# A change to a kernel

A Trainium2 kernel in raw Bass. Each change is traced through the code before it is run; then its result is given, and at the end why.

## The inputs

From the reference program:

~~~python
D_MODEL = 1024
BATCH = 1
SEQ = 512
DEPTH = 1
DEC_BATCH = 1
DEC_SEQ = 256
PAST_LEN = 128
SSM_EXPAND = 2
D_INNER = SSM_EXPAND * D_MODEL
SSM_HEAD_DIM = 64
SSM_HEADS = D_INNER // SSM_HEAD_DIM
SSM_GROUPS = 8
HEADS_PER_GROUP = SSM_HEADS // SSM_GROUPS
D_STATE = 128
CONV_K = 5
CHUNK = 128
CONV_CH = D_INNER + 2 * SSM_GROUPS * D_STATE
DT_MIN = 1e-3
DT_MAX = 1e-1
POOL_WIDTH = D_MODEL
POOL_WINDOWS = (2, 4, 8, 16)
POOL_GROUPS = len(POOL_WINDOWS)
POOL_GROUP_DIM = POOL_WIDTH // POOL_GROUPS
N_EXPERTS = 16
CAPACITY_FACTOR = 2
EXPERT_FF = 2816
EPS = 1e-6
IN_COLS = D_INNER + CONV_CH + 2 * SSM_HEADS + POOL_WIDTH + 2 * D_MODEL
kernel_name = "hybrid_ssd_pool_ec_encoder"
~~~

The reference program's inputs, by name, type and shape:

~~~text
x_prompt: float32 [1, 512, 1024]
x_sample: float32 [1, 256, 1024]
norm_mix_w: float32 [1, 1024]
w_in: float32 [1, 1024, 9280]
conv_w: float32 [1, 5, 4096]
conv_b: float32 [1, 4096]
dt_bias_f: float32 [1, 32]
dt_bias_b: float32 [1, 32]
a_log_f: float32 [1, 32]
a_log_b: float32 [1, 32]
d_skip: float32 [1, 32]
ssm_norm_w: float32 [1, 2048]
w_ssm_out: float32 [1, 2048, 1024]
w_pool: float32 [1, 4, 256, 256]
pool_scale: float32 [1, 1024]
w_o: float32 [1, 1024, 1024]
norm_ffn_w: float32 [1, 1024]
w_router: float32 [1, 1024, 16]
w_gate: float32 [1, 16, 1024, 2816]
w_up: float32 [1, 16, 1024, 2816]
w_down: float32 [1, 16, 2816, 1024]
norm_final_w: float32 [1024]
~~~

## The kernel

This version passes the check below. Parts that the changes do not touch are left out, as marked.

~~~python
from contextlib import ExitStack
import concourse.bass as bass
from concourse import mybir
F32 = mybir.dt.float32
F32R = mybir.dt.float32r
I32 = mybir.dt.int32
U32 = mybir.dt.uint32
ALU = mybir.AluOpType
ACT = mybir.ActivationFunctionType
AX_X = mybir.AxisListType.X
P = 128
D = 1024
KD = D // P
SEQS = (512, 256)
T = sum(SEQS)
NT = T // P
NTP = SEQS[0] // P
# ... lines 18 to 23 left out
CONV_IN = 2 + SEQS[0] + 4 + SEQS[1] + 2
# ... lines 25 to 28 left out
POOL_AT = (PB, PB + SEQS[0] + PB)
POOL_IN = PB + SEQS[0] + PB + SEQS[1] + PB
# ... lines 31 to 35 left out
E = 16
CAPS = tuple(2 * s // E for s in SEQS)
# ... lines 38 to 40 left out
UNITS = (2,) * 11
NU = len(UNITS)
RAW = 3
# ... lines 44 to 46 left out
UW = UT * P * (2 * KD + KD)
EPS = 1e-6
# ... lines 49 to 59 left out
def three(a_hi, a_lo, b_hi, b_lo):
    return (a_hi, b_hi), (a_hi, b_lo), (a_lo, b_hi)
def per_head(ap):
    return ap.unsqueeze(2).to_broadcast([P, H, HD])
class Steps:
    def __init__(self, eng, sem, base=0):
        self.eng, self.sem, self.base, self.n = eng, sem, base, 0
    def __call__(self, ins):
        ins.then_inc(self.sem, 1)
        self.n += 1
        self.eng.wait_ge(self.sem, self.base + self.n)
class Alloc:
    def __init__(self, nc, ctx, held=None, cleared=()):
        self.nc, self.ctx, self.held, self.cleared = nc, ctx, held or ctx, list(cleared)
    def sb(self, name, shape, dt=F32):
        return self.ctx.enter_context(self.nc.sbuf_tensor(name, shape, dt))
# ... lines 76 to 79 left out
    def sems(self, *names):
        return [self.sem(n) for n in names]
def load_unit(sp, A, raw, s_raw, e, u):
# ... lines 83 to 86 left out
    sp.dma_start(raw[:, slot, 0:w], src).then_inc(s_raw[slot], 16)
def mixer(nc, block, signals, A, cst, acs, ys, us, gx, h2, xa, prob, idx, held, e_raw, s_eraw):
    with ExitStack() as ctx:
        a = Alloc(nc, ctx, signals)
        ident, tri_f, tri_b, ones, neg_half = cst
        h_hi, h_lo, edge, pscale, nw, fo, raw, wx_hi, wx_lo = held
        with ExitStack() as scan:
            b = Alloc(nc, scan)
            room = b.sb("room", [P, 4 * 2 * POOL_IN])
            wz_hi, wz_lo = (b.sb(n, [P, 2, KD * P], F32R) for n in ("wz_hi", "wz_lo"))
            head_tab = b.sb("head_tab", [P, G, 5, NT, 2 * H])
            conv_tab = b.sb("conv_tab", [P, G, 4 * (TAPS + 1)])
# ... lines 99 to 105 stand in the diff
                ssq_x = e.sb("ssq_x", [P, NT])
                rstd_x = e.sb("rstd_x", [P, NT])
                bias = e.sb("bias", [P, NH])
                alog = e.sb("alog", [P, NH])
                ea = e.sb("ea", [P, NH])
                v, r, ex, z, q, p, dt, dA, acum, tot = (e.sb(f"h_{n}", [P, NT, NH])
                                                        for n in ("v", "r", "e", "z", "q", "p", "dt", "dA", "acum", "tot"))
# ... lines 113 to 129 left out
        with ExitStack() as proj:
            up_a = Alloc(nc, proj)
            gt = up_a.sb("g_tab", [P, 2, 3, T])
            y_hi, y_lo = [None] * G, [None] * G
            y_hi[G - 1], y_lo[G - 1], y_hi[G - 2] = (up_a.sb(n, [P, 2, T], F32R) for n in ("y_hi7", "y_lo7", "y_hi6"))
            pool_room = up_a.sb("pool_room", [P, 1216])
            y_lo[G - 2] = up_a.sb("y_lo6", [P, 2, T], F32R)
            for g in range(G - 2):
                y_hi[g], y_lo[g] = (up_a.sb(f"{n}{g}", [P, 2, T], F32R) for n in ("y_hi", "y_lo"))
        rows_t = a.sb("rows", [P, KD * T])
        hhT = a.sb("hhT", [P, 2, KD, P])
        sq = a.sb("sq2", [P, D])
        wo_raw4 = a.sb("wo_raw4", [P, 1, D])
# ... lines 143 to 145 left out
        a.sb("rest", [P, (4864 - 4 * D - 4 * KD * E - 32 * 5) // 4])
        wo_hi_t, wo_lo_t = (a.sb(n, [P, KD - 2, D], F32R) for n in ("wo_hi", "wo_lo"))
        nffn = a.sb("nffn", [P, D])
        wo_raw57 = a.sb("wo_raw57", [P, 3, D])
        pblk = a.sb("pblk", [P, NT - NTP, ROWS])
        pt, left = (a.sb(n, [ROWS, SEQS[0]]) for n in ("pt", "left"))
# ... lines 152 to 155 left out
        wo_raw23 = a.sb("wo_raw23", [P, 2, D])
        wo_raw = [None, None, wo_raw23[:, 0], wo_raw23[:, 1], wo_raw4[:, 0], *(wo_raw57[:, i] for i in range(3))]
        wo_hi, wo_lo = ([w[:, 0], w[:, 1], *(t[:, k] for k in range(KD - 2))]
                        for w, t in ((wx_hi, wo_hi_t), (wx_lo, wo_lo_t)))
        xin, x2, hh = (rows_t[:, i * 2 * D:(i + 1) * 2 * D].rearrange("p (s n) -> p s n", s=2) for i in range(3))
# ... lines 161 to 167 left out
        pooled = [room[:, (2 + i) * 2 * POOL_IN:(2 + i) * 2 * POOL_IN + 2 * T].rearrange("p (s n) -> p s n", s=2)
                  for i in range(2)]
        stt = off
        pp = [a.ps(f"pp{i}", [P, 1024]) for i in range(2)]
        ptr_bank, pdg_bank = (a.ps(n, [P, 512]) for n in ("ptr", "pdg"))
        off_banks = a.ps("off_banks", [P, 1024])
        pst_bank, poff_bank = off_banks[:, 0:512], off_banks[:, 512:1024]
        ptr = ptr_bank[:, 0:3 * P].rearrange("p (i n) -> p i n", i=3)
# ... lines 176 to 181 stand in the diff
        pl_hi, pl_lo = (w[:].rearrange("p s n -> p (s n)")[:, 0:2 * T].rearrange("p (s n) -> p s n", s=2)
                        for w in (wz_hi, wz_lo))
        pyt = pst[:, 0, :]
        pyt7 = (pst[:, 0, :], poff[:, 0, :])
        pstate = (pst, poff)
        pcb = (pdg[:, 0:P], poff[:, 0, 0:P])
        p_o = pp
        p_t = off_banks
        p_l = ptr_bank
        p_s = pdg_bank
        m_par, s_ysp, s_wh, s_wl = a.sems("m_par", "s_ysp", "s_wh", "s_wl")
        s_raw = a.sems("s_raw0", "s_raw1")
        m_up = a.sems("m_up0", "m_up1")
        s_yld = a.sems(*[f"s_yld{g}" for g in range(G - 1)])
        s_gt = a.sems("s_gt0", "s_gt1")
        s_yh, s_yl, s_yl7, s_ga, s_gb, s_mg, s_mh, s_ml = a.sems(
            "s_yh", "s_yl", "s_yl7", "s_ga", "s_gb", "s_mg", "s_mh", "s_ml")
        s_bc = a.sems(*[f"s_bc{i}" for i in range(DEC)])
        s_zero, s_go, s_cpar, s_fe, s_head = a.sems("s_zero", "s_go", "s_cpar", "s_fe", "s_head")
        m_fo = a.sems("m_fo0", "m_fo1")
        s_upz, s_win, s_edge, s_pool, s_ph, s_pl = a.sems(
            "s_upz", "s_win", "s_edge", "s_pool", "s_ph", "s_pl")
        s_proj, s_pad, s_tap0, s_tap, s_conv, s_tanh, s_u = a.sems("s_proj", "s_pad", "s_tap0", "s_tap", "s_conv", "s_tanh", "s_u")
        s_zt, s_zs = a.sems("s_zt", "s_zs")
        s_tr, s_xb, s_cbm, s_ct, s_xw = a.sems("s_tr", "s_xb", "s_cbm", "s_ct", "s_xw")
        s_ust, s_stm, s_st = a.sems("s_ust", "s_stm", "s_st")
        s_rel, s_seg, s_exp, s_wf, s_wb, s_m, s_y = a.sems("s_rel", "s_seg", "s_exp", "s_wf", "s_wb", "s_m", "s_y")
        s_ycs, s_yc, s_yz = a.sems("s_ycs", "s_yc", "s_yz")
        s_sq, s_rs, s_yn, s_yt, s_yte = a.sems("s_sq", "s_rs", "s_yn", "s_yt", "s_yte")
        s_wo = [None, None, *a.sems(*[f"r_wo{k}" for k in range(2, KD)])]
        s_x, s_xa, s_h2 = (a.sems(f"{n}0", f"{n}1") for n in ("r_x", "r_xa", "r_h2"))
        m_c, m_n, m_pr, m_pr2, s_woh, s_wol, s_wrn, s_init = a.sems(
            "r_c", "r_n", "r_pr", "r_pr2", "r_woh", "r_wol", "r_wrn", "r_init")
# ... lines 215 to 229 stand in the diff
            return t.rearrange("p c (g d h) -> p c g d h", g=G, d=2)[:, :, :, d, :]
        def is0(g):
            return g == 0
        def weight(g, m):
            if m < 2:
                return m if g == 0 else 8 * g - 2 + m
            return 8 * g + m if g == 0 else 8 * g + m - 2
# ... lines 237 to 282 left out
            return 16 * (n if n < SHARED else (n - SHARED) // 2 + (0 if out_slot(n) else SHARED))
        def width(n):
            return 4 * P if ssm_weight(0) > n >= 8 * G - 2 and not isinstance(LAST[n - (8 * G - 2)], int) else KD * P
        OUTPUTS = last_outputs("p0") + 2
        def unit(n, half):
            return ((wz_hi, wz_lo) if parted(n) else (wx_hi, wx_lo))[half][:, n % 2, 0:width(n)]
        def probs_of(lo, hi):
# ... lines 290 to 301 stand in the diff
            sp.dma_start(pscale[:], A["pool_scale"]).then_inc(m_par, 16)
            sp.dma_start(nw[:], A["ssm_norm"]).then_inc(m_par, 16)
            sp.dma_start(edge[:].rearrange("p q n -> p (q n)"), A["edge"].partition_broadcast(P)).then_inc(m_par, 16)
            def load(n, src):
                if n >= 2:
                    sp.wait_ge(s_wl, n - 1)
                sp.dma_start(raw[:, n % 2, 0:width(n)], src).then_inc(s_raw[n % 2], 16)
# ... lines 309 to 311 left out
            for m in range(2, 6):
                load(weight(0, m), A["w_x"][0, m])
            for g in range(1, G):
                load(weight(g, 0), A["w_x"][g, 0])
                load(weight(g, 1), A["w_x"][g, 1])
                for m in range(2, 6):
                    load(weight(g, m), A["w_x"][g, m])
# ... lines 319 to 343 left out
            for t in range(NT):
# ... lines 345 to 355 left out
                sp.dma_start(h2[t * P:(t + 1) * P, 0:D], hh[:, t % 2, :]).then_inc(s_h2[t % 2], 16)
# ... lines 357 to 360 left out
        def _(pool):
# ... lines 362 to 369 left out
            def ssd(gs):
# ... lines 371 to 373 left out
                pool.sem_inc(s_go, 1)
                for lo, hi in ((0, NTP), (NTP, NT)):
                    col = chunk_col(lo)
                    ins = pool.tensor_copy(ct[:, lo:hi, :].rearrange("p c n -> p (c n)"),
                                           u[:, 3, col:col + (hi - lo) * P])
# ... lines 379 to 382 left out
                for c in range(NT):
# ... lines 384 to 392 left out
                    pool.tensor_tensor(mat[:, c], cbm[:, c, 0, :].unsqueeze(1).to_broadcast([P, H, P]),
                                       head_tab[:, gs, DT, c, 0:H].unsqueeze(2).to_broadcast([P, H, P]), ALU.mult)\
# ... lines 395 to 401 left out
            def group_rstd(gs):
                pool.wait_ge(s_sq, 6 * gs + NT)
                pool.sem_inc(s_go, 1)
                rs = Steps(pool, s_rs, 2 * gs)
                rs(pool.tensor_scalar(ssq[:], ssq[:], 1.0 / GW, EPS, ALU.mult, ALU.add))
                rs(pool.tensor_tensor(rstd[:], ssq[:], neg_half[:], ALU.pow))
# ... lines 408 to 413 left out
            def load_up(n):
                q = POOL_ORDER[n]
                if n >= 2:
                    pool.wait_ge(s_pool, n - 1)
                for lo, hi, at in ((0, SEQS[0], POOL_AT[0]), (SEQS[0], T, POOL_AT[1])):
                    pool.dma_start(up[n % 2][:, :, at:at + hi - lo],
                                   us[2 * q:2 * q + 2, :, lo:hi].rearrange("i p t -> p i t")).then_inc(m_up[n % 2], 16)
# ... lines 421 to 432 stand in the diff
                ssd(gs)
                rest(gs)
            pool.wait_ge(s_u, 4 * G)
            pool.memset(room[:, 0:4 * POOL_IN], 0.0).then_inc(s_upz, 1)
            pool.wait_ge(s_upz, 1)
            pool.wait_ge(m_fo[0], 16 * 8)
            pool.sem_inc(s_go, 1)
# ... lines 440 to 451 left out
            pool.sem_inc(s_go, 1)
# ... lines 453 to 464 left out
            pool.sem_inc(s_go, 1)
# ... lines 466 to 468 left out
            pool.sem_inc(s_go, 1)
            pool.tensor_tensor(wr[:], wr[:], nffn_c[:].unsqueeze(2).to_broadcast([P, KD, E]), ALU.mult).then_inc(s_wrn, 1)
            pool.wait_ge(s_proj, summed(2 * KD - 1))
            pool.sem_inc(s_go, 1)
            for sem in prepared:
                pool.sem_clear(sem)
            pool.memset(pblk[:], -1.0).then_inc(s_init, 1)
            for t in range(NT):
                pool.wait_ge(s_sq2, t + 1)
                rs = Steps(pool, s_rs2, 2 * t)
                rs(pool.tensor_scalar(ssq_r[:, t:t + 1], ssq_r[:, t:t + 1], 1.0 / D, EPS, ALU.mult, ALU.add))
                rs(pool.tensor_tensor(rstd_r[:, t:t + 1], ssq_r[:, t:t + 1], neg_half[:, 0:1], ALU.pow))
        @block.scalar
        def _(act):
            def high(n):
                act.wait_ge(s_raw[n % 2], 16 * (n // 2 + 1))
                if before(n):
                    act.wait_ge(s_proj, before(n))
                act.activation(unit(n, 0), raw[:, n % 2, 0:width(n)], ACT.Copy).then_inc(s_wh, 1)
            def fill_out(k):
# ... lines 489 to 491 left out
                if k < 8:
                    act.activation(out_buf[out_slot(n)], pp[k % 2][:, 0:T], ACT.Copy).then_inc(s_fe, 1)
                else:
                    act.activation(out_buf[out_slot(n)], pp[n % 2][:, 0:T], ACT.Tanh, scale=0.5).then_inc(s_fe, 1)
# ... lines 496 to 508 left out
            def pool_out(q, i):
# ... lines 510 to 512 left out
                act.activation(out_buf[out_slot(n)], pp[n % 2][:, 0:T], ACT.Copy,
# ... lines 514 to 516 left out
            def pooled_high(n):
                act.wait_ge(s_pool, n + 1)
                act.wait_ge(s_proj, mapped_in(POOL_ORDER[n - 1], 1) if n else projected(G - 1, 5))
                act.activation(pl_hi, pooled[1 - POOL_ORDER[n] % 2], ACT.Copy).then_inc(s_ph, 1)
# ... lines 521 to 541 left out
            def tanh_z(g, j):
                lo, hi = (0, NTP) if j == 4 else (NTP, NT)
                act.wait_ge(s_proj, projected(g, j))
                if not is0(g):
                    act.wait_ge(s_yz, 6 * g + (hi - NT))
                act.activation(zs[:, lo:hi, :].rearrange("p c w -> p (c w)"), pp[j % 2][:, 0:(hi - lo) * GW],
                               ACT.Tanh, scale=0.5).then_inc(s_zt, 1)
            def rows(gs, c):
# ... lines 550 to 555 left out
                act.activation(btok[:, c, :], ptr[:, 2, :], ACT.Copy).then_inc(s_xb, 1)
# ... lines 557 to 566 left out
            def square(gs, c):
# ... lines 568 to 572 left out
                act.activation(sqj[:], y[:, c, :], ACT.Square, accum_out=ssq[:, c:c + 1]).then_inc(s_sq, 1)
# ... lines 574 to 596 left out
            def merged_high(i):
                act.wait_ge(s_mg, i + 1)
                act.activation(h_hi[:, i, :], gt[:, i % 2, 0, :], ACT.Copy).then_inc(s_mh, 1)
# ... lines 600 to 769 left out
            def wo_high(k):
                act.wait_ge(s_wo[k], 16)
                act.activation(wo_hi[k], wo_raw[k], ACT.Copy).then_inc(s_woh, 1)
            def row_square(t):
# ... lines 774 to 776 left out
                act.activation(sq[:], x2[:, t % 2, :], ACT.Square, accum_out=ssq_r[:, t:t + 1]).then_inc(s_sq2, 1)
            def row_turned(t):
# ... lines 779 to 781 left out
                act.activation(hhT[:, t % 2].rearrange("p k n -> p (k n)"), p_t[:], ACT.Copy).then_inc(s_ht, 1)
            def softmax_exp(t):
                act.wait_ge(s_nb, 1 if t < NTP else 2)
                act.activation(prob[:, t, :], p_l[:, t * E:(t + 1) * E], ACT.Exp, bias=mxl[:, t:t + 1],
                               scale=rstd_r[:, t:t + 1], accum_out=den[:, t:t + 1]).then_inc(s_e, 1)
            def sums_out(lo, hi):
                for d, sign in enumerate((1.0, -1.0)):
                    rows_d = slice(d * G * H, (d + 1) * G * H)
                    ins = act.activation(acT[rows_d, lo:hi].rearrange("r c l -> r (c l)"), p_T[rows_d, 0:(hi - lo) * P],
                                         ACT.Copy, scale=sign)
                ins.then_inc(s_copy, 1)
            act.dma_start(ident[:], A["ident"]).then_inc(m_const, 16)
            act.dma_start(tri_f[:], A["tri_f"]).then_inc(m_const, 16)
            act.dma_start(tri_b[:], A["tri_b"]).then_inc(m_const, 16)
# ... lines 796 to 811 stand in the diff
            first_tap(0, 0)
            high(weight(0, 2))
            to_pad(0, 1)
            first_tap(0, 1)
            high(weight(0, 3))
            tanh_conv(0, 0)
            act.wait_ge(s_absv, 1)
            act.activation(ex[:], ex[:], ACT.Exp).then_inc(s_act, 1)
            high(weight(0, 4))
            tanh_conv(0, 1)
            high(weight(0, 5))
            to_pad(0, 2)
            first_tap(0, 2)
            act.wait_ge(s_cumT, 1)
# ... lines 826 to 828 left out
            act.activation(v[:], v[:], ACT.Exp).then_inc(s_act, 1)
            act.activation(z[:], acum[:], ACT.Exp).then_inc(s_act, 1)
            act.activation(q[:], tot[:], ACT.Exp).then_inc(s_act, 1)
            act.wait_ge(s_cumT, 2)
            sums_out(NTP, NT)
            act.wait_ge(s_copy, 2)
# ... lines 835 to 840 left out
            high(weight(1, 0))
            high(weight(1, 1))
# ... lines 843 to 863 left out
        def _(pe):
            def channels(g, j, part):
                if part == 0:
# ... lines 867 to 870 left out
                    pe.wait_ge(s_wl, weight(g, j) + 1)
                rows(j, weight(g, j), part)
            def rows(slot, n, part):
                n0, n1 = (SEQS[0], T) if part == 2 else (0, SEQS[0])
                for k in range(KD) if part == 2 else range(part * KD // 2, (part + 1) * KD // 2):
                    for i, (w, h) in enumerate(three(wx_hi, wx_lo, h_hi, h_lo)):
                        mm = pe.matmul(pp[slot % 2][:, n0:n1], w[:, n % 2, k * P:(k + 1) * P], h[:, k, n0:n1],
# ... lines 878 to 880 left out
            def fill(k, part):
                if part == 0:
# ... lines 883 to 888 left out
                    pe.wait_ge(s_wl, fill_weight(k) + 1)
                rows(k if k < EARLY else EARLY + last_outputs(k), fill_weight(k), part)
            def pool_map(n, i):
# ... lines 892 to 894 left out
                pe.wait_ge(s_wl, pool_weight(q) + 1)
# ... lines 896 to 903 left out
            def gate_rows(g, c):
                j, part = (4, c) if c < NTP else (5, c - NTP)
                if part == 0:
# ... lines 907 to 910 left out
                    pe.wait_ge(s_wl, weight(g, 5) + 1)
# ... lines 912 to 1050 left out
            def scan_out(gs, i):
                pe.wait_ge(*((s_fe, EARLY + OUTPUTS - 1 + i) if i < 2 else (s_ga, i - 1)))
                for half in range(2):
                    n = 2 * i + half
                    pe.wait_ge(s_wl, ssm_weight(n) + 1)
                    for k in range(KD):
# ... lines 1057 to 1061 left out
                        for n0, n1 in ((0, SEQS[0]), (SEQS[0], T)):
                            for j, (w, x) in enumerate(three(wx_hi, wx_lo, y_hi[kk // 2], y_lo[kk // 2])):
                                mm = pe.matmul(pp[i % 2][:, n0:n1], w[:, half, k * P:(k + 1) * P], x[:, kk % 2, n0:n1],
                                               start=(kk == 0 and j == 0), stop=(kk == 2 * KD - 1 and j == 2))
                    mm.then_inc(s_proj, 1)
            def keep_warm(n, to):
                for _ in range(n):
                    pe.matmul(to, ident[:], ident[:], start=True, stop=True)
            def rows_out(t, k0, k1):
                if k0 == 0:
                    pe.wait_ge(*((s_ga, KD - 1 + t) if t < 2 else (s_x2, t - 1)))
                for k in range(k0, k1):
                    pe.wait_ge(s_ml, k + 1)
                    pe.wait_ge(*((s_wl, ssm_weight(2 * KD + k) + 1) if k < 2 else (s_wol, k - 1)))
                    for n in range(2):
                        cols = slice(n * 512, (n + 1) * 512)
                        for i, (m, w) in enumerate(three(h_hi, h_lo, wo_hi, wo_lo)):
# ... lines 1079 to 1082 left out
            def route(t):
# ... lines 1084 to 1086 left out
                for k in range(KD):
                    mm = pe.transpose(p_t[:, k * P:(k + 1) * P], x2[:, t % 2, k * P:(k + 1) * P], ident[:])
# ... lines 1089 to 1096 left out
            def residual():
# ... lines 1098 to 1120 left out
                for b in range(NTP):
                    mm = pe.transpose(p_s[0:E, b * P:(b + 1) * P], prob[:, b, :], ident[:])
# ... lines 1123 to 1131 left out
                pe.wait_ge(s_cp, 1)
                pe.wait_ge(s_picks, 1)
                pe.transpose(p_s[0:CAPS[0], 256:256 + E], picks[0:E, :], ident[0:E, 0:E])
                pe.wait_ge(s_pb, 1)
                for b in range(NT - NTP):
                    mm = pe.transpose(p_s[0:ROWS, b * P:(b + 1) * P], pblk[:, b, :], ident[:])
                mm.then_inc(s_pt, 1)
# ... lines 1139 to 1161 stand in the diff
            for c in range(NT):
                for k in range(KD):
                    mm = pe.matmul(p_dt[:, c, :], hT[:, k, c * P:(c + 1) * P], wdt[:, k, :],
                                   start=(k == 0), stop=(k == KD - 1))
            mm.then_inc(s_dt, 1)
            for part in range(3):
                channels(0, 2, part)
# ... lines 1169 to 1171 left out
            for c in range(NT):
                for t, w in ((p_f, tri_f), (p_b, tri_b), (p_tot, ones)):
                    mm = pe.matmul(t[:, c, :], w[:], dA[:, c, :], start=True, stop=True)
            mm.then_inc(s_cum, 1)
            for c in range(NTP):
                for d, w in enumerate((tri_f, tri_b)):
                    mm = pe.matmul(p_T[d * G * H:(d + 1) * G * H, c * P:(c + 1) * P], dAd[:, d, c, :], w[:],
                                   start=True, stop=True)
            mm.then_inc(s_cumT, 1)
            channels(0, 3, 2)
            pe.wait_ge(s_copy, 1)
            for c in range(NTP, NT):
                for d, w in enumerate((tri_f, tri_b)):
                    mm = pe.matmul(p_T[d * G * H:(d + 1) * G * H, (c - NTP) * P:(c - NTP + 1) * P], dAd[:, d, c, :],
                                   w[:], start=True, stop=True)
            mm.then_inc(s_cumT, 1)
            for c in range(NT):
                gate_rows(0, c)
            pe.wait_ge(s_copy, 2)
# ... lines 1191 to 1195 left out
        def _(dve):
            def low(n):
                dve.wait_ge(s_wh, n + 1)
                dve.tensor_tensor(unit(n, 1), raw[:, n % 2, 0:width(n)], unit(n, 0).bitcast(F32), ALU.subtract)\
                   .then_inc(s_wl, 1)
            sums = Steps(dve, s_win)
            def pool_sum(n, s):
# ... lines 1203 to 1212 left out
                sums(dve.tensor_tensor(dst[:, :, 0:length], src[:, :, 0:length], src[:, :, shift:shift + length],
                                       ALU.add))
            def pool_in(n):
# ... lines 1216 to 1220 left out
                for at, length in zip(POOL_AT, SEQS):
                    left = src[:, :, at - half:at]
                    ins = dve.tensor_tensor(left, left, edge[:, q, 0:half].unsqueeze(1).to_broadcast([P, 2, half]),
                                            ALU.mult)
                    if half > 1:
                        right = src[:, :, at + length - 2 * half + 1:at + length - half]
                        ins = dve.tensor_tensor(right, right,
                                                edge[:, q, half:w - 1].unsqueeze(1).to_broadcast([P, 2, half - 1]),
# ... lines 1229 to 1231 left out
                for at, lo, length in zip(POOL_AT, (0, SEQS[0]), SEQS):
                    ins = dve.scalar_tensor_tensor(out=pooled[1 - q % 2][:, :, lo:lo + length],
                                                   in0=src[:, :, at - half:at - half + length], scalar=1.0 / w,
                                                   in1=src_in[:, :, at:at + length], op0=ALU.mult, op1=ALU.subtract)
                ins.then_inc(s_pool, 1)
            def pooled_low(n):
                dve.wait_ge(s_ph, n + 1)
                dve.tensor_tensor(pl_lo, pooled[1 - POOL_ORDER[n] % 2], pl_hi.bitcast(F32), ALU.subtract)\
# ... lines 1240 to 1251 left out
            def silu(g, j):
                dve.wait_ge(s_tanh, 4 * g + (j + 1))
                dve.wait_ge(s_conv, 4 * g + (j + 1))
                dve.scalar_tensor_tensor(out=u[:, j, :], in0=th[:, j % 2, :], scalar=1.0, in1=u[:, j, :],
                                         op0=ALU.add, op1=ALU.mult).then_inc(s_u, 1)
            def gate(g, j):
                lo, hi = (0, NTP) if j == 4 else (NTP, NT)
                dve.wait_ge(s_zt, 2 * g + (j - 3))
                flat = zs[:, lo:hi, :].rearrange("p c w -> p (c w)")
                dve.scalar_tensor_tensor(out=flat, in0=flat, scalar=1.0, in1=pp[j % 2][:, 0:(hi - lo) * GW],
                                         op0=ALU.add, op1=ALU.mult).then_inc(s_zs, 1)
            def y_low(g):
                for i in range(2):
                    dve.wait_ge(s_yh, 2 * g + i + 1)
                    dve.scalar_tensor_tensor(out=y_lo[g][:, i, :], in0=y_lo[g][:, i, :].bitcast(F32),
                                             scalar=nw[:, 2 * g + i:2 * g + i + 1], in1=y_hi[g][:, i, :].bitcast(F32),
                                             op0=ALU.mult, op1=ALU.subtract).then_inc(s_yl, 1)
# ... lines 1269 to 1280 left out
            def merged_in(i):
# ... lines 1282 to 1286 left out
                dve.scalar_tensor_tensor(out=t_a, in0=t_a, scalar=1.0, in1=pp[i % 2][:, 0:T],
                                         op0=ALU.add, op1=ALU.mult).then_inc(s_ga, 1)
            def merged_out(i):
# ... lines 1290 to 1292 left out
                dve.tensor_tensor(t_a, t_a, t_b, ALU.add).then_inc(s_mg, 1)
                if i < KD - 1:
                    merged_low(i)
            def merged_low(i):
                t_a = gt[:, i % 2, 0, :]
                dve.wait_ge(s_mh, i + 1)
                dve.tensor_tensor(h_lo[:, i, :], t_a, h_hi[:, i, :].bitcast(F32), ALU.subtract).then_inc(s_ml, 1)
# ... lines 1300 to 1323 left out
            def carry(gs, k):
# ... lines 1325 to 1336 left out
                dve.tensor_tensor(st[:, k], stt[:], pstate[k % 2], ALU.add).then_inc(s_st, 1)
            N_YCS = sum(2 + (c in FWD_STATE) + (c in BWD_STATE) - 1 for c in range(NT))
            def combine(gs, c, ycs):
# ... lines 1340 to 1350 left out
                dve.tensor_tensor(y[:, c, :], y[:, c, :], off[:, dirs[-1], :], ALU.add).then_inc(s_yc, 1)
# ... lines 1352 to 1516 left out
            def wo_low(k):
                dve.wait_ge(s_woh, k - 1)
                dve.tensor_tensor(wo_lo[k], wo_raw[k], wo_hi[k].bitcast(F32), ALU.subtract).then_inc(s_wol, 1)
            def add(t):
# ... lines 1521 to 1527 left out
                dve.tensor_tensor(x2[:, t % 2, :], p_o[t % 2][:], xin[:, t % 2, :], ALU.add).then_inc(s_x2, 1)
# ... lines 1529 to 1537 left out
            def softmax(part, between=None):
                lo, hi = (0, NTP) if part == 0 else (NTP, NT)
                dve.wait_ge(s_l, hi)
                dve.wait_ge(s_rs2, 2 * hi)
                dve.tensor_reduce(mxl[:, lo:hi], p_l[:, lo * E:hi * E].rearrange("p (t e) -> p t e", t=hi - lo),
                                  AX_X, ALU.max, negate=True).then_inc(s_mx, 1)
                dve.wait_ge(s_mx, part + 1)
                dve.tensor_tensor(mxl[:, lo:hi], mxl[:, lo:hi], rstd_r[:, lo:hi], ALU.mult).then_inc(s_nb, 1)
                if between:
                    between()
                dve.wait_ge(s_e, hi)
                dve.reciprocal(den[:, lo:hi], den[:, lo:hi]).then_inc(s_den, 1)
                dve.wait_ge(s_den, part + 1)
                if part:
                    dve.tensor_tensor(pblk[:, :, 32:ROWS], prob[:, lo:hi, :],
                                      den[:, lo:hi].unsqueeze(2).to_broadcast([P, hi - lo, E]), ALU.mult).then_inc(s_pb, 1)
                dve.tensor_tensor(prob[:, lo:hi, :], prob[:, lo:hi, :],
                                  den[:, lo:hi].unsqueeze(2).to_broadcast([P, hi - lo, E]), ALU.mult).then_inc(s_pr, 1)
            ch = Steps(dve, s_ch)
            def chosen(part):
                return ((slice(0, E), SEQS[0], CAPS[0]), (slice(32, ROWS), SEQS[1], CAPS[1]))[part]
            def values(part):
                r, n, _ = chosen(part)
# ... lines 1561 to 1564 left out
            def top(part, i):
                r, n, _ = chosen(part)
                ch(dve.max(tops[r, 8 * i:8 * i + 8], (left if i else pt)[r, 0:n]))
            def found(part, i):
                r, n, _ = chosen(part)
                ch(dve.max_index(place[r, 8 * i:8 * i + 8], tops[r, 8 * i:8 * i + 8], (left if i else pt)[r, 0:n]))
            def dropped(part, i):
                r, n, _ = chosen(part)
# ... lines 1573 to 1578 left out
            def numbered(part):
                r, _, cap = chosen(part)
                dve.tensor_scalar(picks[r, 0:cap], place[r, 0:cap], float(part * SEQS[0]), None, ALU.add).then_inc(s_picks, 1)
            def residual():
                add(0)
                add(1)
                norm(0)
                norm(1)
                add(2)
                norm(2)
                add(3)
# ... lines 1590 to 1593 left out
                add(4)
# ... lines 1595 to 1599 left out
                add(5)
# ... lines 1601 to 1604 left out
                numbered(0)
                softmax(1, lambda: norm(5))
                values(1)
                for i in range(CAPS[1] // 8):
                    best(1, i)
                numbered(1)
                dve.wait_ge(s_ia, 1)
# ... lines 1612 to 1628 stand in the diff
            dve.tensor_scalar(conv_tab[:], conv_tab[:], 0.5, None, ALU.mult).then_inc(s_cpar, 1)
            dve.tensor_scalar(nw[:], nw[:], 0.5, None, ALU.mult).then_inc(s_cpar, 1)
            dve.wait_ge(s_cpar, 3)
            low(weight(0, 2))
            low(weight(0, 3))
            conv(0, 0)
            dve.wait_ge(s_dt, 1)
            chain = Steps(dve, s_dve)
            chain(dve.tensor_tensor(v[:], p_dt, bias[:].unsqueeze(1).to_broadcast([P, NT, NH]), ALU.add))
# ... lines 1638 to 1640 left out
            dve.wait_ge(s_act, 2)
            chain(dve.tensor_scalar(z[:], ex[:], 2.0, None, ALU.add))
# ... lines 1643 to 1646 left out
            for k in range(LOG_TERMS - 2, 0, -1):
                chain(dve.scalar_tensor_tensor(out=p[:], in0=p[:], scalar=1.0 / (2 * k + 1), in1=q[:],
                                               op0=ALU.add, op1=ALU.mult))
            chain(dve.scalar_tensor_tensor(out=p[:], in0=p[:], scalar=1.0, in1=z[:], op0=ALU.add, op1=ALU.mult))
            chain(dve.scalar_tensor_tensor(out=dt[:], in0=p[:], scalar=2.0, in1=r[:], op0=ALU.mult, op1=ALU.add))
            dve.scalar_tensor_tensor(out=dA[:], in0=dt[:], scalar=-1.0,
                                     in1=ea[:].unsqueeze(1).to_broadcast([P, NT, NH]),
# ... lines 1654 to 1659 left out
            low(weight(0, 4))
            silu(0, 1)
            low(weight(0, 5))
            conv(0, 2)
            silu(0, 2)
            dve.wait_ge(s_cum, 1)
# ... lines 1666 to 1668 left out
            dve.tensor_tensor(v[:], tot[:], acum[:], ALU.subtract).then_inc(s_de, 1)
            dve.tensor_copy(head_tab[:, :, ACUM], by_group(acum[:]))
            conv(0, 3)
            dve.wait_ge(s_act, 3)
            chain(dve.tensor_tensor(p[:], v[:], dt[:], ALU.mult))
            dve.tensor_copy(head_tab[:, :, DTDE], by_group(p[:]))
            dve.wait_ge(s_act, 5)
# ... lines 1676 to 1678 left out
            low(weight(1, 0))
            low(weight(1, 1))
# ... lines 1681 to 1688 left out
        return prepared, (*((sem, 16 * NT // 2) for sem in (*s_xa, *s_h2)), (s_idx, 1), (m_pr, 16), (m_pr2, 16))
def experts(nc, block, signals, cleared, mixed, A, cst, raw, s_raw, h2, xa, idx, outs):
    with ExitStack() as ctx:
        a = Alloc(nc, ctx, signals, cleared)
        ident, neg_half = cst[0], cst[4]
# ... lines 1694 to 1698 left out
        xe = a.sb("xe", [SLOTS, D + E])
# ... lines 1700 to 1705 left out
        ye = a.sb("ye", [SLOTS, D])
        nfin = a.sb("nfin", [P, D])
        tok = a.sb("tok", [SLOTS, T])
        hot = a.sb("hot", [SLOTS, T], F32R)
# ... lines 1710 to 1712 left out
        xf, of, spare = (raw[:, (NU * E + i) % RAW].rearrange("p (t n) -> p t n", t=NT) for i in range(3))
# ... lines 1714 to 1719 left out
        s_wh, s_wl, s_gu, s_dn, s_hid, s_t, s_hl, s_xl, s_ye, s_free = a.sems(
            "e_wh", "e_wl", "e_gu", "e_dn", "e_hid", "e_t", "e_hl", "e_xl", "e_ye", "e_free")
        s_tg, s_sg, s_hh, s_ig, s_is, s_g, s_xt, s_xh, s_sc, s_aff = a.sems(
            "e_tg", "e_sg", "e_hh", "e_ig", "e_is", "e_g", "e_xt", "e_xh", "e_sc", "e_aff")
        s_go = a.sem("e_go")
        f_x = a.sems(*[f"f_x{t}" for t in range(NT)])
        f_n, f_hot, f_idx, f_ya, f_yd, f_p, f_add, f_sq, f_rs, f_o, f_out = a.sems(
# ... lines 1727 to 1753 left out
        def _(sp):
            def load(e, u):
                n = NU * e + u
                sp.wait_ge(s_wh, 3 * n + 3)
                sp.wait_ge(s_wl, 3 * n + 3)
# ... lines 1759 to 1770 left out
            sp.wait_ge(s_wh, 3 * NU * E + 3)
            sp.wait_ge(s_wl, 3 * NU * E + 3)
# ... lines 1773 to 1775 left out
            for t in range(NT):
                out, row = (outs[0], t * P) if t < NTP else (outs[1], (t - NTP) * P)
                for i, cols in enumerate(halves(t)):
                    sp.wait_ge(f_o, t + i + 1)
                    sp.dma_start(out[0, row:row + P, cols], of[:, t, cols]).then_inc(f_out, 16)
            sp.wait_ge(f_out, 16 * (NT + 1))
        @block.gpsimd
        def _(pool):
            def gather(e):
                pool.tensor_copy(idx_g[:], idx[:, e:e + 1]).then_inc(s_ig, 1)
                pool.wait_ge(s_ig, e + 1)
                pool.sem_inc(s_go, 1)
                pool.indirect_dma_start(xe[:], None, h2, bass.IndirectOffsetOnAxis(ap=idx_g[:, 0:1], axis=0))\
                    .then_inc(s_g, 16)
            def affinity(e):
                pool.wait_ge(s_xt, e + 1)
                pool.tensor_copy(aff[:, e:e + 1], xe[:, D + e:D + e + 1]).then_inc(s_aff, 1)
                pool.wait_ge(s_aff, e + 1)
            def scatter(e):
# ... lines 1795 to 1797 left out
                pool.sem_inc(s_go, 1)
                pool.indirect_dma_start(xa, bass.IndirectOffsetOnAxis(ap=idx_s[:, 0:1], axis=0), ye[:], None,
                                        compute_op=ALU.add).then_inc(s_sc, 16)
                pool.wait_ge(s_sc, 16 * e + 16)
                pool.sem_inc(s_free, 1)
            listed(pool)
            pool.sem_inc(s_free, 1)
# ... lines 1805 to 1819 left out
        def _(act):
            def high(e, u, k):
                n = NU * e + u
                if k == 0:
                    act.wait_ge(s_raw[n % RAW], 16 * (n // RAW + 1))
                    act.wait_ge(s_gu, n + 1)
                if k == 2:
                    act.wait_ge(s_dn, n + 1)
                lo, hi, at = pieces(UNITS[u])[k]
                act.activation(wh[:, n % 2, at:at + hi - lo], raw[:, n % RAW, lo:hi], ACT.Copy).then_inc(s_wh, 1)
            def tokens(e, side):
                act.wait_ge(s_xt, e + 1)
                act.activation(tiles(xh[:, side, :]), turned, ACT.Copy).then_inc(s_xh, 1)
            def result(e):
# ... lines 1834 to 1837 left out
                act.activation(ye[:], p_y[0:SLOTS, :], ACT.Copy, scale=aff[:, e:e + 1]).then_inc(s_ye, 1)
            def unit(e, u, ahead=None, done=None, ready=False):
                n = NU * e + u
                nt = UNITS[u]
                if ahead and not ready:
                    high(*ahead, 0)
                    high(*ahead, 1)
                act.wait_ge(s_gu, n + 3)
                act.wait_ge(s_hid, n + 1)
                act.activation(tg[:, n % 2, 0:nt * P], p_gu[n % 2][0:SLOTS, 0:nt * P], ACT.Tanh, scale=0.5)\
                   .then_inc(s_tg, 1)
                if ahead:
                    high(*ahead, 2)
                if done is not None:
                    result(done)
                act.wait_ge(s_t, n + 3)
                act.wait_ge(s_dn, n + 1)
                act.activation(hh[:, n % 2, 0:nt * SLOTS], p_h[n % 2][:, 0:nt * SLOTS], ACT.Copy)\
                   .then_inc(s_hh, 1)
# ... lines 1857 to 1863 left out
            def last_result():
# ... lines 1865 to 1868 left out
                for half in range(2):
                    cols = slice(half * 512, (half + 1) * 512)
                    act.activation(ye_hi[:, cols], p_y[0:SLOTS, cols], ACT.Copy, scale=aff[:, E - 1:E]).then_inc(f_ya, 1)
            def square(t):
# ... lines 1873 to 1875 left out
                act.activation(sqf, total(t), ACT.Square, accum_out=ssq[:, t:t + 1]).then_inc(f_sq, 1)
            stored(act)
            act.sem_inc(s_ye, 1)
            act.sem_inc(s_wh, W0)
# ... lines 1880 to 1891 left out
        def _(dve):
            def low(e, u, k):
                n = NU * e + u
                lo, hi, at = pieces(UNITS[u])[k]
                to = slice(at, at + hi - lo)
                dve.wait_ge(s_wh, 3 * n + (W0 + k + 1))
                dve.tensor_tensor(wl[:, n % 2, to], raw[:, n % RAW, lo:hi], wh[:, n % 2, to].bitcast(F32),
                                  ALU.subtract).then_inc(s_wl, 1)
            def tokens(e, side):
                dve.wait_ge(s_xh, e + 1)
                dve.tensor_tensor(tiles(xl[:, side, :]), turned, tiles(xh[:, side, :].bitcast(F32)),
                                  ALU.subtract).then_inc(s_xl, 1)
            def unit(e, u, ahead=None):
                n = NU * e + u
                nt = UNITS[u]
                w = nt * P
                if ahead:
                    low(*ahead, 0)
                    low(*ahead, 1)
                dve.wait_ge(s_tg, n + 1)
                dve.scalar_tensor_tensor(out=tg[:, n % 2, 0:w], in0=tg[:, n % 2, 0:w], scalar=1.0,
                                         in1=p_gu[n % 2][0:SLOTS, 0:w], op0=ALU.add, op1=ALU.mult)\
                   .then_inc(s_sg, 1)
                dve.wait_ge(s_sg, n + 1)
                dve.wait_ge(s_t, n + 1)
                dve.scalar_tensor_tensor(out=hid[:, n % 2, 0:w], in0=tg[:, n % 2, 0:w], scalar=0.5,
                                         in1=p_gu[n % 2][0:SLOTS, w:2 * w], op0=ALU.mult, op1=ALU.mult)\
                   .then_inc(s_hid, 1)
                if ahead:
                    low(*ahead, 2)
                dve.wait_ge(s_hh, n + 1)
                dve.tensor_tensor(hl[:, n % 2, 0:nt * SLOTS], p_h[n % 2][:, 0:nt * SLOTS],
                                  hh[:, n % 2, 0:nt * SLOTS].bitcast(F32), ALU.subtract).then_inc(s_hl, 1)
# ... lines 1925 to 1945 left out
            def add(t):
                dve.wait_ge(f_x[t], 16)
                dve.wait_ge(f_p, t + 1)
                dve.tensor_tensor(xf[:, t, :], p_f[t], xf[:, t, :], ALU.add).then_inc(f_add, 1)
# ... lines 1950 to 1955 left out
            dve.sem_inc(s_wl, W0)
            dve.sem_inc(s_hid, 2)
            dve.sem_inc(s_hl, 2)
            dve.sem_inc(s_xl, 1)
# ... lines 1960 to 1974 left out
        def _(pe):
            def gate_up(e, u, side, half):
                n = NU * e + u
                pe.wait_ge(s_wl, 3 * n + (W0 + half + 1))
# ... lines 1979 to 1990 left out
            def turn(e, u):
                n = NU * e + u
                pe.wait_ge(s_hid, n + 3)
                pe.wait_ge(s_hl, n + 1)
# ... lines 1995 to 1998 left out
            def down(e, u):
# ... lines 2000 to 2003 left out
                pe.wait_ge(s_hl, n + 3)
                pe.wait_ge(s_wl, 3 * n + (W0 + 3))
# ... lines 2006 to 2033 left out
            pe.sem_inc(s_gu, 2)
            pe.sem_inc(s_dn, 2)
            pe.sem_inc(s_t, 2)
# ... lines 2037 to 2072 left out
def build(nc, A, outs):
# ... lines 2074 to 2079 left out
    with ExitStack() as signals, ExitStack() as ctx, nc.Block() as block:
        a = Alloc(nc, ctx, signals)
        cst = [a.sb(n, [P, P]) for n in ("ident", "tri_f", "tri_b", "ones")] + [a.sb("neg_half", [P, NT])]
        idx = a.sb("idx", [SLOTS, E], I32)
        prob = a.sb("prob", [P, NT, E])
        with ExitStack() as early:
            f = Alloc(nc, early)
            h_hi, h_lo = (f.sb(n, [P, KD, T], F32R) for n in ("h_hi", "h_lo"))
# ... lines 2088 to 2092 left out
            wx_hi, wx_lo = (f.sb(n, [P, 2, KD * P], F32R) for n in ("wx_hi", "wx_lo"))
            held = (h_hi, h_lo, edge, pscale, nw, fo, w_raw, wx_hi, wx_lo)
            held_size = 4 * (2 * KD * T + NQ * WINDOWS[-1] + KD + 2 * G + T + 6 * KD * P)
        raw = a.sb("raw", [P, RAW, UW])
        s_raw = a.sems(*[f"e_raw{i}" for i in range(RAW)])
# ... lines 2098 to 2101 left out
def kernel(**inputs):
# ... lines 2103 to 2133 left out
    for nt in UNITS:
# ... lines 2135 to 2137 left out
        unit = np.concatenate([gu, dn], axis=2).reshape(E, -1)
# ... lines 2139 to 2178 left out
    A = {k[3:]: nc.dram_tensor(k, v.shape, _mybir.dt.from_np(v.dtype), kind="ExternalInput").ap()
         for k, v in arrays.items()}
    outs = [nc.dram_tensor(f"out_{i}", (1, s, D), F32, kind="ExternalOutput").ap() for i, s in enumerate(SEQS)]
# ... lines 2182 to 2184 left out
~~~

## The check

Each version is built for the chip and then run in the instruction-level simulator with its race detector on. The run must end, and the outputs must be finite and agree with the reference within bounds. A version can fail by a data race, a semaphore race, a deadlock, NaN or inf, wrong values, a read of memory that it has not written, or a refusal by the build. The simulator fills memory that was never written with NaN and refuses most reads of bytes that still belong to an earlier tile.

## Change 1, to the kernel above

~~~diff
--- before.py
+++ after.py
@@ -99,7 +99,7 @@
             skip_tab = b.sb("skip_tab", [P, G, H])
             with ExitStack() as first:
                 e = Alloc(nc, first)
-                x_rows = e.sb("x_rows", [P, NT, D])
+                sqT = e.sb("sqT", [P, KD, T])
                 hT = e.sb("hT", [P, KD, T])
                 wdt = e.sb("wdt", [P, KD, NH])
                 nmix = e.sb("nmix", [P, KD])
@@ -176,6 +176,7 @@
         pst, poff = (t.rearrange("p (d w) -> p d w", d=2) for t in (pst_bank, poff_bank))
         pdg = pdg_bank[:, 0:GW]
         p_bc = off_banks[:, 0:T]
+        p_ss = pdg_bank[:, 0:NT]
         p_dt, p_f, p_b, p_tot = (t[:, 0:NT * NH].rearrange("p (c n) -> p c n", c=NT)
                                  for t in (ptr_bank, pst_bank, poff_bank, pdg_bank))
         p_T = ptr_bank[0:2 * G * H, :]
@@ -215,15 +216,18 @@
         s_o, s_x2, s_sq2, s_rs2, s_h, s_t, s_ht, s_l, s_mx, s_nb, s_e, s_den, s_pr = a.sems(
             "r_o", "r_x2", "r_sq", "r_rs", "r_h", "r_t", "r_ht", "r_l", "r_mx", "r_nb", "r_e", "r_den", "r_prob")
         s_pb, s_pt, s_cp, s_ch, s_picks, s_ia, s_idx = a.sems("c_pb", "c_pt", "c_cp", "c_ch", "c_picks", "c_ia", "c_idx")
-        m_x = a.sems(*[f"m_x{c}" for c in range(NT)])
         m_small, m_const, m_acs = a.sems("m_small", "m_const", "m_acs")
         m_xT = a.sems(*[f"m_xT{k}" for k in range(KD)])
-        s_ssq, s_rstd, s_rows, s_hT = a.sems("s_ssq", "s_rstd", "s_rows", "s_hT")
+        s_sqT, s_ssum, s_ssq, s_rstd, s_rows, s_hT = a.sems(
+            "s_sqT", "s_ssum", "s_ssq", "s_rstd", "s_rows", "s_hT")
         s_dt, s_dve, s_act, s_cum, s_cumT, s_copy = a.sems("s_dt", "s_dve", "s_act", "s_cum", "s_cumT", "s_copy")
         s_hh, s_hl = a.sems("s_hh", "s_hl")
         s_neg, s_absv, s_ones, s_dA, s_de = a.sems("s_neg", "s_absv", "s_ones", "s_dA", "s_de")
-        prepared = (*m_x, *m_xT, m_small, s_ssq, s_rstd, s_rows, s_hT, s_dt, s_dve, s_act, s_cum, s_cumT, s_copy,
+        prepared = (*m_xT, m_small, s_sqT, s_ssum, s_ssq, s_rstd, s_rows, s_hT, s_dt, s_dve, s_act, s_cum, s_cumT, s_copy,
                     s_hh, s_hl, s_neg, s_absv, s_ones, s_dA, s_de)
+        parts = ((0, SEQS[0]), (SEQS[0], T))
+        shares = (*((0, *part) for part in parts), *((k, 0, T) for k in range(1, KD)))
+        squares = (*((k, 0, T) for k in range(KD - 1)), *((KD - 1, *part) for part in parts))
         def by_group(t):
             return t.rearrange("p c (g x) -> p g c x", g=G)
         def by_dir(t, d):
@@ -290,12 +294,11 @@
             return h2[lo * P:hi * P, D:D + E].rearrange("(c p) e -> p c e", p=P)
         @block.sync
         def _(sp):
-            for c in range(NT):
-                sp.dma_start(x_rows[:, c], A["x"][c]).then_inc(m_x[c], 16)
             for k in range(KD):
-                if 1 <= k <= 2:
-                    sp.dma_start(raw[:, k - 1], A["w_x"][0, k - 1]).then_inc(s_raw[k - 1], 16)
                 sp.dma_start(hT[:, k], A["xT"][k]).then_inc(m_xT[k], 16)
+                if k == 5:
+                    sp.dma_start(raw[:, 0], A["w_x"][0, 0]).then_inc(s_raw[0], 16)
+            sp.dma_start(raw[:, 1], A["w_x"][0, 1]).then_inc(s_raw[1], 16)
             sp.dma_start(wdt[:], A["w_dt"]).then_inc(m_small, 16)
             sp.dma_start(conv_tab[:], A["conv_tab"]).then_inc(m_par, 16)
             sp.dma_start(skip_tab[:], A["d_skip"]).then_inc(m_par, 16)
@@ -421,12 +424,14 @@
             pool.memset(ones[:], 1.0).then_inc(s_ones, 1)
             pool.memset(neg_half[:], -0.5).then_inc(s_neg, 1)
             pool.memset(pad, 0.0).then_inc(s_zero, 1)
-            pool.wait_ge(s_ssq, NT)
+            pool.wait_ge(s_neg, 1)
+            pool.wait_ge(s_rstd, 1)
             pool.sem_inc(s_go, 1)
-            row = Steps(pool, s_rstd)
-            row(pool.tensor_scalar(ssq_x[:], ssq_x[:], 1.0 / D, EPS, ALU.mult, ALU.add))
-            pool.wait_ge(s_neg, 1)
-            row(pool.tensor_tensor(rstd_x[:], ssq_x[:], neg_half[:], ALU.pow))
+            pool.tensor_tensor(rstd_x[:], ssq_x[:], neg_half[:], ALU.pow).then_inc(s_rstd, 1)
+            pool.wait_ge(s_wh, weight(0, 1) + 1)
+            pool.sem_inc(s_go, 1)
+            pool.tensor_tensor(unit(weight(0, 1), 1), raw[:, 1, :], unit(weight(0, 1), 0).bitcast(F32), ALU.subtract)\
+                .then_inc(s_wl, 1)
             for c in range(DEC):
                 load_bc(0, c)
             for gs in range(G - 1):
@@ -796,16 +801,16 @@
             act.dma_start(nmix[:], A["norm_mix"]).then_inc(m_const, 16)
             act.dma_start(bias[:], A["dt_bias"].partition_broadcast(P)).then_inc(m_const, 16)
             act.dma_start(alog[:], A["a_log"].partition_broadcast(P)).then_inc(m_const, 16)
-            for c in range(NT):
-                act.wait_ge(m_x[c], 16)
-                act.activation(x_rows[:, c, :], x_rows[:, c, :], ACT.Square, accum_out=ssq_x[:, c:c + 1]).then_inc(s_ssq, 1)
+            for k, lo, hi in squares:
+                act.wait_ge(m_xT[k], 16)
+                act.activation(sqT[:, k, lo:hi], hT[:, k, lo:hi], ACT.Square).then_inc(s_sqT, 1)
+            high(weight(0, 0))
+            high(weight(0, 1))
+            for i, (k, lo, hi) in enumerate(shares):
+                act.wait_ge(s_hT, i + 1)
+                act.activation(h_hi[:, k, lo:hi], hT[:, k, lo:hi], ACT.Copy).then_inc(s_hh, 1)
             act.wait_ge(m_const, 96)
             act.activation(ea[:], alog[:], ACT.Exp).then_inc(s_act, 1)
-            high(weight(0, 0))
-            high(weight(0, 1))
-            for k in range(KD):
-                act.wait_ge(s_hT, k + 1)
-                act.activation(h_hi[:, k, :], hT[:, k, :], ACT.Copy).then_inc(s_hh, 1)
             act.wait_ge(s_zero, 1)
             act.wait_ge(s_cpar, 2)
             to_pad(0, 0)
@@ -1139,23 +1144,34 @@
                 pe.wait_ge(s_picks, 2)
                 pe.matmul(p_s[CAPS[0]:SLOTS, 256:256 + E], picks[32:ROWS, 0:CAPS[1]], ident[32:ROWS, 32:ROWS],
                           start=True, stop=True).then_inc(s_ia, 1)
+            pe.wait_ge(s_ones, 1)
+            pe.wait_ge(m_xT[3], 16)
+            for _ in range(13):
+                pe.matmul(pp[0][:, 0:P], ones[:], ones[:], start=True, stop=True)
+            for i, (lo, hi) in enumerate(parts):
+                pe.wait_ge(s_ssum, KD - 1 + i)
+                for c in range(lo // P, hi // P):
+                    mm = pe.matmul(p_ss[:, c:c + 1], sqT[:, KD - 1, c * P:(c + 1) * P], ones[:, 0:1], start=True, stop=True)
+            mm.then_inc(s_ssq, 1)
             pe.wait_ge(m_const, 96)
+            keep_warm(5, pp[0][:, 0:P])
+            pe.wait_ge(s_rstd, 2)
+            for lo, hi in parts:
+                for c in range(lo // P, hi // P):
+                    mm = pe.matmul(p_bc[:, c * P:(c + 1) * P], rstd_x[:, c:c + 1].to_broadcast([P, P]), ident[:],
+                                   start=True, stop=True)
+                mm.then_inc(s_rows, 1)
             keep_warm(8, pp[0][:, 0:P])
-            pe.wait_ge(s_ones, 1)
-            pe.wait_ge(s_rstd, 2)
-            for c in range(NT):
-                mm = pe.matmul(p_bc[:, c * P:(c + 1) * P], rstd_x[:, c:c + 1].to_broadcast([P, P]), ident[:],
-                               start=True, stop=True)
-            mm.then_inc(s_rows, 1)
-            keep_warm(24, pp[0][:, 0:P])
-            pe.wait_ge(s_wl, weight(0, 1) + 1)
-            for k in range(KD):
-                pe.wait_ge(s_hl, k + 1)
+            pe.wait_ge(s_wl, weight(0, 0) + 1)
+            for i, (k, lo, hi) in enumerate(shares):
+                pe.wait_ge(s_hl, i + 1)
                 for j in range(2):
-                    for n0, n1 in ((0, SEQS[0]), (SEQS[0], T)):
-                        for i, (w, h) in enumerate(three(wx_hi, wx_lo, h_hi, h_lo)):
+                    if i == 0 and j == 1:
+                        pe.wait_ge(s_wl, weight(0, 1) + 1)
+                    for n0, n1 in [(n0, n1) for n0, n1 in parts if lo <= n0 and n1 <= hi]:
+                        for x, (w, h) in enumerate(three(wx_hi, wx_lo, h_hi, h_lo)):
                             mm = pe.matmul(pp[j][:, n0:n1], w[:, j, k * P:(k + 1) * P], h[:, k, n0:n1],
-                                           start=(k == 0 and i == 0), stop=(k == KD - 1 and i == 2))
+                                           start=(k == 0 and x == 0), stop=(k == KD - 1 and x == 2))
                     if k == KD - 1:
                         mm.then_inc(s_proj, 1)
             pe.wait_ge(m_small, 16)
@@ -1612,17 +1628,26 @@
                 dve.tensor_copy(idx[:], p_s[0:SLOTS, 256:256 + E]).then_inc(s_idx, 1)
                 dve.wait_ge(s_idx, 1)
             dve.wait_ge(m_const, 96)
+            for i, (k, lo, hi) in enumerate(squares[1:]):
+                dve.wait_ge(s_sqT, i + 2)
+                if i:
+                    dve.wait_ge(s_ssum, min(i, KD - 2))
+                dve.tensor_tensor(sqT[:, k, lo:hi], sqT[:, k - 1, lo:hi], sqT[:, k, lo:hi], ALU.add).then_inc(s_ssum, 1)
+            dve.wait_ge(s_ssq, 1)
+            dve.tensor_scalar(ssq_x[:], p_ss, 1.0 / D, EPS, ALU.mult, ALU.add).then_inc(s_rstd, 1)
             low(weight(0, 0))
-            low(weight(0, 1))
-            dve.wait_ge(s_rows, 1)
-            for k in range(KD + 1):
-                if k < KD:
-                    dve.wait_ge(m_xT[k], 16)
-                    dve.scalar_tensor_tensor(out=hT[:, k, :], in0=hT[:, k, :], scalar=nmix[:, k:k + 1],
-                                             in1=p_bc, op0=ALU.mult, op1=ALU.mult).then_inc(s_hT, 1)
-                if k:
-                    dve.wait_ge(s_hh, k)
-                    dve.tensor_tensor(h_lo[:, k - 1, :], hT[:, k - 1, :], h_hi[:, k - 1, :].bitcast(F32), ALU.subtract)\
+            dve.wait_ge(m_const, 96)
+            for i in range(len(shares) + 1):
+                if i < len(shares):
+                    k, lo, hi = shares[i]
+                    if k == 0:
+                        dve.wait_ge(s_rows, i + 1)
+                    dve.scalar_tensor_tensor(out=hT[:, k, lo:hi], in0=hT[:, k, lo:hi], scalar=nmix[:, k:k + 1],
+                                             in1=p_bc[:, lo:hi], op0=ALU.mult, op1=ALU.mult).then_inc(s_hT, 1)
+                if i:
+                    k, lo, hi = shares[i - 1]
+                    dve.wait_ge(s_hh, i)
+                    dve.tensor_tensor(h_lo[:, k, lo:hi], hT[:, k, lo:hi], h_hi[:, k, lo:hi].bitcast(F32), ALU.subtract)\
                        .then_inc(s_hl, 1)
             dve.wait_ge(m_par, 80)
             dve.tensor_scalar(pscale[:], pscale[:], 0.5, None, ALU.mult).then_inc(s_cpar, 1)
~~~

### Trace

1. Hunks in order.
- Allocation: `x_rows` [P,NT,D] becomes `sqT` [P,KD,T], 6144 fp32 per partition either way.
- PSUM view: `p_ss = pdg_bank[:, 0:NT]`.
- Names: `m_x` is dropped, `s_sqT` and `s_ssum` are added, the `prepared` list changes, and the tuples `parts`, `shares`, `squares` appear.
- SP: the row loads go; `raw[:,0]` loads after `hT[:,5]`, and `raw[:,1]` after all of `hT`.
- Pool: the first statistic step moves to DVE. Pool keeps the `pow` and gains the low half of weight 1, with an increment of `s_wl`.
- ACT: squares of `hT` into `sqT`; `high` 0 and 1; then `h_hi` by shares.
- PE: warm matmuls, column sums into `p_ss`, broadcast into `p_bc` in two parts, first projection by shares.
- DVE: running sum over `sqT`, scale and EPS from `p_ss`, `low(0)` only, `hT` and `h_lo` by shares.

2. Does the chain over `sqT` count right? `squares` has k=0..6 over 0:768, then (7,0,512) and (7,512,768): nine entries. `squares[1:]` gives i=0..7. At i=0 DVE waits `s_sqT` 2 and adds blocks 0 and 1. At i=3 (k=4) it waits `s_sqT` 5 and `s_ssum` 3, which covers block 3. At i=6 it waits 8 and 6; at i=7 it waits 9 and `min(7,6)`=6, both reading block 6. PE waits `s_ssum` 7 for columns 0:512 and 8 for 512:768. These are increments of one FIFO engine. Counts agree.

3. Are the `p_ss` operands legal and ordered? lhsT is `sqT[:,7,c*P:(c+1)*P]`, 128x128, and rhs is `ones[:,0:1]`; the output is column c. Every matmul starts and stops, so nothing accumulates over another column. The Trainium skill's PSUM page says that a first matmul clears bits and not data, so the six columns survive. `mm.then_inc(s_ssq, 1)` sits on the last matmul, and matmuls finish in order. `ones` is covered by `pe.wait_ge(s_ones, 1)`. DVE reads the bank after `s_ssq` 1. The later `p_tot` write to that bank follows PE's `s_rstd` 2 wait, which follows DVE's `s_rstd` increment. Closed.

4. Is `s_rstd` safe with two engines incrementing? DVE raises it to 1. Pool waits `s_rstd` 1 and only then raises it to 2 with the `pow`. PE waits 2. The increments are ordered by Pool's wait. `neg_half` is guarded by `s_neg` 1. Closed.

5. Does overwriting `hT` race with ACT's squares or the loads? The DVE sums wait for `s_sqT` up to 9, so every square read is done before the first scaled write, and each square waited for its `m_xT[k]`. The removed DVE waits on `m_xT[k]` are covered through ACT.

6. Does splitting `p_bc` cause a bank conflict? Columns 0:512 lie in the first bank of `off_banks`, 512:768 in the second. DVE's share 0 waits `s_rows` 1 and reads the first bank while PE may be writing the second. Share 1 waits `s_rows` 2; share 2 onward reads both, after that wait. Different banks do not collide. `rstd_x` is read after `s_rstd` 2. Closed.

7. Is the projection by shares whole? Share 0 runs (0,512) for j=0,1, share 1 runs (512,768), and shares 2..8 run both parts for k=1..7. Each bank region starts at k=0 with x=0 and stops at k=7 with x=2. `s_hl` is waited at i+1, up to 9; DVE raises it once per share. `s_proj` gains 2, as before. The inner variable is now `x`, so `i` stays intact. The warm matmuls into `pp[0][:,0:P]` precede the starts on the same engine.

8. Is there a cycle? ACT's squares need only loads. DVE's sums need ACT; PE's sums need DVE; DVE's `tensor_scalar` needs PE; Pool's `pow` needs DVE. ACT's `high` 0 and 1 need `s_raw` 16, reached once by each load. ACT's `h_hi` waits `s_hT`, which needs DVE's `low(0)`, itself waiting only on `s_wh` 1. `m_const` 96 comes from six DMAs. No cycle shows.

9. Who now raises `s_wl`? On DVE, `low(0)` waits `s_wh` 1, reads `raw[:,0]`, writes `wx_lo` slot 0 and does `.then_inc(s_wl, 1)`. On Pool the new subtract waits `s_wh` at `weight(0,1)+1` = 2, reads `raw[:,1]`, writes slot 1 and also does `.then_inc(s_wl, 1)`. Formerly both came from DVE in order, so the value 1 meant weight 0. The question is whether anything puts DVE's increment before Pool's.

10. Pool's predecessors are `s_rstd` 1, from the `tensor_scalar` in front of `low(0)`, its own `pow`, and ACT's second `high`. None comes from `low(0)`. DVE's predecessors for `low(0)` include nothing from Pool's subtract. ACT runs `high(0)` and `high(1)` back to back without waiting for DVE. If both `high` calls finish before the statistic, DVE and Pool can run their subtracts together. The Trainium skill's overview states that engines run in parallel and synchronise only through semaphores. The two increments are therefore unordered.

11. Which waits depend on the value 1? PE has `pe.wait_ge(s_wl, weight(0, 0) + 1)`, which is `s_wl` >= 1. Either increment can meet it. The following `s_hl` 1 wait does place PE's matmul after `low(0)` in DVE order, but the `s_wl` wait itself stays ambiguous. SP's `load` has `sp.wait_ge(s_wl, n - 1)`; for n = `weight(0,2)` = 2 it waits for 1 and then writes `raw[:, 0]`. If Pool's increment arrives first, SP refills slot 0 while `low(0)` may still read it. No `s_hl` guard is printed there. Lines 309 to 311 just before that load are left out.

12. Do later waits recover? `s_wl` >= 2 needs both increments, and the j=1 wait and the load of n=3 use 2, so those are sound. DVE's `low(2)` raises it to 3, and its `s_wh` 3 comes from ACT's `high(2)`, which waits for the slot-0 reload. The ambiguity is confined to the value 1, which two engines consult.

13. Is Pool's subtract itself legal? Its operands are SBUF tensors of 1024 columns: `raw[:,1,:]` and the width of weight 1, with the high half viewed as F32. No PSUM is touched, which matters as GpSimd cannot reach it. The reads of `raw[:,1]` and `wx_hi` slot 1 follow `s_wh` 2.

14. Weighing: sizes, sums, banks and statistics close. The fault is the shared counter `s_wl`: Pool and DVE raise it with no order between them, and waits for 1 can be met by either. That ambiguity exists on every schedule as a semaphore race. The refill of `raw[:,0]` under `low(0)` is the possible data race that follows from it, on schedules where Pool finishes first. The forecast is a semaphore race reported on `s_wl`.

Verdict before the run: it fails with a semaphore race (chance of passing: 8 in 100).

### Result

The version failed with a semaphore race.

~~~text
SemaphoreRace: SP (I-69) waits for semaphore $106 s_wl >= 1, which can be met by DVE (I-9305) (incremented it to 1) and also by Pool (I-314) (incremented it to 2): on hardware the wait may pass after either.
~~~

## Trying a fix

Steps 9 to 11 found this: the SP wait (I-69) for `s_wl` >= 1 accepts DVE's increment (I-9305) or Pool's (I-314). Pool must wait for DVE's first increment before raising `s_wl`; this covers both SP and PE and keeps the split work.

~~~diff
--- before.py
+++ after.py
@@ -429,4 +429,5 @@
             pool.sem_inc(s_go, 1)
             pool.tensor_tensor(rstd_x[:], ssq_x[:], neg_half[:], ALU.pow).then_inc(s_rstd, 1)
+            pool.wait_ge(s_wl, weight(0, 0) + 1)
             pool.wait_ge(s_wh, weight(0, 1) + 1)
             pool.sem_inc(s_go, 1)
~~~

Pool's increment now follows the DVE increment that a wait for 1 counts, so both waits mean weight 0. `low(0)` needs nothing from Pool after the `pow`, so no cycle forms. Waits for 2 rely on `low(weight(0, 2))` following PE's own wait, likely through the left-out `before(2)` and `s_proj`. A second fault in the reused early memory could still show, but the repair probably passes. Chance of passing: 83 in 100.

The patched version passed the check.

The run confirms that one Pool wait in front of the new subtract settles `s_wl`, and no second fault showed; the patched version was not run on a chip. It cures the fault and keeps the subtract on Pool, but gives up its overlap with `low(weight(0, 0))`. That waits for 2 are safe through `before(2)` and `s_proj` was the try's guess at left-out lines; the pass fits it.

## Why change 1 failed

A wait for at least a count is unambiguous when each increment that it does not count is ordered after the wait, or after the increments that it counted. Before the change both came from DVE, whose queue the Trainium skill's PSUM page calls strict FIFO. The change moved the second to Pool, and nothing ordered it after the first.

A run on a chip could go wrong: if Pool finishes first, SP may refill `raw[:, 0]` under `low`, giving wrong weights (not run).

The trace in hindsight. Steps 9 to 11 decided it, and they hold.

The result settles that the order DVE then Pool in the run did not excuse the wait. Step 11's refill rests partly on left-out lines, as it says, and that harm was not run. The patched version shows that the subtract could stay on Pool once its increment was ordered.

To carry over. When work that increments a shared counter moves to another engine, check every wait below the final count: it is unambiguous when each increment that the wait does not count is ordered after that wait, or after the increments that it counts.
